# A change to a kernel

A Trainium2 kernel in Tile. Each change is traced through the code before it is run; then its result is given, and at the end why.

## The inputs

From the reference program:

~~~python
D_MODEL = 2048
BATCH = 1
SEQ = 256
DEPTH = 1
CHUNK = 64
MIX_W = D_MODEL // 2
N_BRANCH = 3
LRU_W = MIX_W
LRU_BLOCKS = 16
LRU_BW = LRU_W // LRU_BLOCKS
CONV_W = 4
LRU_C = 8.0
ATT_HEADS = 8
ATT_HD = MIX_W // ATT_HEADS
ATT_LEFT_CHUNKS = 8
ATT_BAND = (ATT_LEFT_CHUNKS + 1) * CHUNK
MAX_REL = 128
N_REL = 2 * MAX_REL + 1
SSM_W = MIX_W
SSM_GROUP = 16
SSM_G = SSM_W // SSM_GROUP
SSM_P = 64
FFN_HIDDEN = -(-8 * D_MODEL // (3 * 256)) * 256
IN_SPLITS = [LRU_W, LRU_W, MIX_W, MIX_W, MIX_W, SSM_W]
IN_W = sum(IN_SPLITS) + N_BRANCH * D_MODEL
NORM_EPS = 1e-6
MASK_VALUE = -1e30
kernel_name = "hybrid_gated_lru_chunkattn_s5_encoder"
~~~

The reference program's inputs, by name, type and shape:

~~~text
x: float32 [1, 256, 2048]
norm_mix_g: float32 [1, 2048]
w_in: float32 [1, 2048, 12288]
gate_bias: float32 [1, 3, 2048]
lru_conv_w: float32 [1, 4, 1024]
lru_conv_b: float32 [1, 1024]
lru_wa: float32 [1, 16, 64, 64]
lru_ba: float32 [1, 1024]
lru_wx: float32 [1, 16, 64, 64]
lru_bx: float32 [1, 1024]
lru_lambda: float32 [1, 1024]
attn_rel_bias: float32 [1, 8, 257]
ssm_a_re: float32 [1, 64, 64]
ssm_a_im: float32 [1, 64, 64]
ssm_b_re: float32 [1, 64, 64, 16]
ssm_b_im: float32 [1, 64, 64, 16]
ssm_c_re: float32 [1, 64, 16, 64]
ssm_c_im: float32 [1, 64, 16, 64]
ssm_d: float32 [1, 1024]
ssm_log_step: float32 [1, 64]
ssm_w_glu: float32 [1, 1024, 2048]
w_branch: float32 [1, 3, 1024, 2048]
w_out: float32 [1, 2048, 2048]
norm_ffn_g: float32 [1, 2048]
w_ffn_gate: float32 [1, 2048, 5632]
w_ffn_up: float32 [1, 2048, 5632]
w_ffn_down: float32 [1, 5632, 2048]
norm_final_g: float32 [2048]
~~~

## The kernel

This version passes the check below. Parts that the changes do not touch are left out, as marked.

~~~python
import math
from contextlib import ExitStack
import numpy as np
import concourse.bass as bass
import concourse.tile as tile
from concourse import mybir
from concourse._compat import with_exitstack
F32 = mybir.dt.float32
F32R = mybir.dt.float32r
BF16 = mybir.dt.bfloat16
I32 = mybir.dt.int32
AF = mybir.ActivationFunctionType
ALU = mybir.AluOpType
AX = mybir.AxisListType
P = 128
S = 256
D = 2048
KT = D // P
MW = 1024
HID = 5632
NH = 8
EPS = 1e-6
MASK = -1e30
UK = 2
RAWB = 4
LEAD = 5
PARTB = 3
AHEAD = 2
WARM = 9
NORM_STEP = 13
ROOM = 0.4
LO_WEIGHT = 1.22
ROOM_ACT = 1.5
W_AP = 0.2
W_MIN = 0.15
MAGIC = 12582912.0
LOG2E = 1.4426950408889634
LN2_HI = 0.693359375
LN2_LO = -2.12194440e-4
TWO_PI = 2.0 * math.pi
# ... lines 41 to 43 left out
SIN_S = 6.283185005187988
RB_EXT = 384
C_ID = 0
C_IOTA = 128
C_BM = 384
C_CM = 386
C_HPI = 390
C_TINY = 391
C_N = 392
R_G1, R_G2, R_CW, R_CB, R_BA, R_BX, R_LAM, R_D, R_S5 = 0, 16, 32, 64, 72, 80, 88, 96, 104
R_N = 200
class Meter:
    def __init__(self, eng, load, key, weigh):
        self._eng, self._load, self._key, self._weigh = eng, load, key, weigh
    def __getattr__(self, name):
        fn = getattr(self._eng, name)
        def call(*args, **kw):
            self._load[self._key] += self._weigh(name, args, kw)
            return fn(*args, **kw)
        return call
def _free(ap):
    n = 1
    for s in ap.shape[1:]:
        n *= s
    return n
def _weigh_vec(name, args, kw):
    n = _free(args[0]) / 960.0
    per = {"tensor_scalar": 0.55, "tensor_copy": 0.8, "memset": 0.55, "tensor_tensor_scan": 2.0}.get(name, 1.0)
    if name in ("tensor_scalar", "scalar_tensor_tensor") and not isinstance(args[2], float):
        return W_AP + n
    return W_MIN + per * n
def _weigh_act():
    tables = {AF.Exp: {0}, AF.Tanh: {0, 11}, AF.Gelu_apprx_tanh: {11}, AF.Sin: {9}, AF.Sqrt: {3}}
    now = [3]
    def weigh(name, args, kw):
        if name == "dma_start":
            return 0.05
        w = 0.2 + _free(args[0]) / 1200.0
        if name == "activation":
            need = tables.get(args[2])
            if need and now[0] not in need:
                now[0] = min(need)
                w += 0.3
            if "accum_out" in kw:
                w += 0.1
        return w
    return weigh
def _weigh_pe(name, args, kw):
    n = _free(args[0])
    return 0.109 if name == "transpose" else (0.2267 if n == 512 else 0.0009 * n + 0.02)
@with_exitstack
def trunk(
# ... lines 96 to 98 left out
):
    nc = tc.nc
    ctx.enter_context(tc.manual_schedule())
    state = {"done": 0}
    load = {"vec": 0.0, "act": 0.0, "pe": 0.0}
    vec = Meter(nc.vector, load, "vec", _weigh_vec)
    act = Meter(nc.scalar, load, "act", _weigh_act())
    pe = Meter(nc.tensor, load, "pe", _weigh_pe)
    pool = nc.gpsimd
    x, out, w_in, w_glu, w_out = x[0], out[0], w_in[0], ssm_w_glu[0], w_out[0]
    w_gate, w_up, w_down = w_ffn_gate[0], w_ffn_up[0], w_ffn_down[0]
    const = ctx.enter_context(tc.tile_pool(name="const", bufs=1))
    wp = ctx.enter_context(tc.tile_pool(name="wp", bufs=3))
    big = ctx.enter_context(tc.tile_pool(name="big", bufs=1))
    tp = ctx.enter_context(tc.tile_pool(name="tp", bufs=2))
    pm = ctx.enter_context(tc.tile_pool(name="pm", bufs=4, space=bass.MemoryType.PSUM))
    ps = ctx.enter_context(tc.tile_pool(name="ps", bufs=2, space=bass.MemoryType.PSUM))
    taken = {"sm": -9}
    def sm(name):
        taken["sm"] = state["done"]
        return ps.tile([P, 512], F32, tag="sm", name=name, bufs=2)
    def sm_free():
        while state["done"] < taken["sm"] + 1:
            yield None
    xa = big.tile([P, 2, D], F32, tag="A", name="xa")
    xf = big.tile([P, KT, S], F32, tag="B", name="xf")
    cst = const.tile([P, C_N], F32, name="cst")
    prm = const.tile([P, R_N], F32, name="prm")
    warm = tp.tile([P, 512], BF16, tag="t", name="warm")
    wsc = const.tile([P, 1], F32, name="wsc")
    pool.memset(warm, 0.0)
    pool.memset(wsc, 1.0)
    wps = sm("warm_ps")
    for _ in range(WARM):
        pe.matmul(wps, warm[:, :P], warm, start=True, stop=True)
    ident = cst[:, C_ID:C_ID + P]
    iota = cst[:, C_IOTA:C_IOTA + S]
    g1 = prm[:, R_G1:R_G1 + KT]
    def split(dst_hi, dst_lo, src, scale=None):
        if scale is None:
            act.copy(dst_hi, src)
            vec.tensor_sub(dst_lo, src, dst_hi.bitcast(F32))
        else:
            act.activation(dst_hi, src, AF.Identity, scale=scale)
            vec.scalar_tensor_tensor(dst_lo, src, scale, dst_hi.bitcast(F32), ALU.mult, ALU.subtract)
    def rstd_of(dst, ss, scr):
        v, t = scr[:, 0:2], scr[:, 2:4]
        vec.tensor_scalar(v, ss, 1.0 / D, EPS, ALU.mult, ALU.add)
        act.activation(t, v, AF.Sqrt)
        vec.reciprocal(dst, t)
        vec.tensor_mul(t, dst, dst)
        vec.tensor_mul(t, t, v)
        vec.tensor_scalar(t, t, -0.5, 1.5, ALU.mult, ALU.add)
        vec.tensor_mul(dst, dst, t)
    def expacc(dst, src, tmp):
        xc, kf, r = (tmp[:, i] for i in range(3))
        ki = tmp[:, 3].bitcast(I32)
        vec.tensor_scalar(xc, src, -104.0, 89.0, ALU.max, ALU.min)
        vec.tensor_scalar(kf, xc, LOG2E, MAGIC, ALU.mult, ALU.add)
        vec.tensor_scalar(kf, kf, MAGIC, None, ALU.subtract)
        vec.scalar_tensor_tensor(r, kf, -LN2_HI, xc, ALU.mult, ALU.add)
        vec.scalar_tensor_tensor(r, kf, -LN2_LO, r, ALU.mult, ALU.add)
        vec.tensor_scalar(ki, kf, 127.0, 0.0, ALU.add, ALU.max)
        vec.tensor_scalar(ki, ki, 23, None, ALU.logical_shift_left)
        yield 0
        vec.tensor_scalar(xc, r, 1.0 / 5040, None, ALU.mult)
        for c in (720, 120, 24, 6, 2, 1):
            vec.scalar_tensor_tensor(xc, xc, 1.0 / c, r, ALU.add, ALU.mult)
        vec.tensor_scalar(xc, xc, 1.0, None, ALU.add)
        vec.tensor_mul(dst, xc, ki.bitcast(F32))
        yield 0
    steps = []
    raws, his, los = {}, {}, {}
    on_load, on_step, place = {}, {}, {}
    late, late_pe = {}, {}
    def later(n, fn):
        late.setdefault(state["done"] + n, []).append(fn)
    def later_pe(n, fn):
        late_pe.setdefault(state["done"] + n, []).append(fn)
    def add_job(src, kt, c0, body, pre=None):
        for k0 in range(0, kt, UK):
            steps.append((src, k0, c0, body, kt, pre if k0 == 0 else None))
    def load_unit(i):
        if i >= len(steps):
            return
        if i in on_load:
            on_load[i]()
        src, k0, c0 = steps[i][:3]
        raw = wp.tile([P, UK, 512], F32, tag="raw", name="raw", bufs=RAWB)
        raws[i] = raw
        if i > 1:
            nc.sync.dma_start(
                raw, src[k0 * P:(k0 + UK) * P, c0:c0 + 512].rearrange("(k p) n -> p k n", p=P))
        else:
            for kk in range(UK):
                if i == 0:
                    nc.sync.dma_start(xf[:, kk, :], x_fm[:, kk, :])
                nc.sync.dma_start(raw[:, kk, :], src[(k0 + kk) * P:(k0 + kk + 1) * P, c0:c0 + 512])
    def hi_part(i, kk=slice(None)):
        if i >= len(steps):
            return
        if i not in his:
            if i in place:
                his[i], los[i] = place[i]()
            else:
                his[i] = wp.tile([P, UK, 512], F32R, tag="hi", name="hi", bufs=PARTB)
                los[i] = wp.tile([P, UK, 512], F32R, tag="lo", name="lo", bufs=PARTB)
        act.copy(his[i][:, kk, :], raws[i][:, kk, :])
    def lo_part(i, kk=slice(None)):
        if i < len(steps):
            vec.tensor_sub(los[i][:, kk, :], raws[i][:, kk, :], his[i][:, kk, :].bitcast(F32))
    def as_body(get_x, evac):
        acc = {}
        def body(i, k0, kt):
            xh, xl = get_x()
            if k0 == 0:
                for h in range(2):
                    acc[h] = pm.tile([P, 512], F32, tag="mm", name="mm")
            hi, lo = his.pop(i), los.pop(i)
            raws.pop(i)
            for kk in range(UK):
                k = k0 + kk
                for h in range(2):
                    hs = slice(h * P, (h + 1) * P)
                    pe.matmul(acc[h], xh[:, k, hs], hi[:, kk, :], start=k == 0, stop=False)
                    pe.matmul(acc[h], xl[:, k, hs], hi[:, kk, :], start=False, stop=False)
                    pe.matmul(acc[h], xh[:, k, hs], lo[:, kk, :], start=False, stop=k == kt - 1)
            if k0 + UK == kt:
                evac(dict(acc))
        return body
    xth = big.tile([P, KT, S], F32R, tag="TH", name="xth")
    xtl = big.tile([P, KT, S], F32R, tag="TL", name="xtl")
    def transpose_tokens(src, kt0, name):
        t = sm(name)
        for i in range(2):
            for h in range(2):
                pe.transpose(t[:, i * S + h * P:i * S + (h + 1) * P], src(h, kt0 + i), ident)
        return t
    def load_x(c):
        if c > 0:
            nc.sync.dma_start(xf[:, 2 * c:2 * c + 2, :], x_fm[:, 2 * c:2 * c + 2, :])
    def load_xa(i):
        h, q = divmod(i, 2)
        nc.sync.dma_start(xa[:, h, q * MW:(q + 1) * MW], x[h * P:(h + 1) * P, q * MW:(q + 1) * MW])
    def prep_x(c):
        for k in (2 * c, 2 * c + 1):
            split(xth[:, k, :], xtl[:, k, :], xf[:, k, :], g1[:, k:k + 1])
    mix = ctx.enter_context(ExitStack())
    mx = mix.enter_context(tc.tile_pool(name="mx", bufs=1))
    ss = const.tile([P, 2], F32, name="ss")
    scr = const.tile([P, 4], F32, name="scr")
    rstd = const.tile([P, 2], F32, name="rstd")
    ssx = const.tile([P, 2, 2], F32, name="ssx")
    def x_square(i):
        h, q = divmod(i, 2)
        junk = mx.tile([P, MW], F32, tag="bd", name="junk")
        act.activation(junk, xa[:, h, q * MW:(q + 1) * MW], AF.Square, accum_out=ssx[:, h, q:q + 1])
        if i == 3:
            vec.tensor_reduce(ss, ssx, AX.X, ALU.add)
            rstd_of(rstd, ss, scr)
    u = mx.tile([P, NH, S], F32, name="u")
    yt = {}
    O_LX, O_LG, O_Q, O_K, O_V, O_U, O_G = 0, 1024, 2048, 3072, 4096, 5120, 6144
    ready = set()
    def proj_job(off, evac, pre=None):
        def when_normed(acc):
            later(max(1, NORM_STEP + 1 - state["done"]), lambda: evac(acc))
        add_job(w_in, KT, off, as_body(lambda: (xth, xtl), when_normed), pre)
    def fm_evac(name, dst):
        def evac(acc):
            t = tp.tile([P, 2, 512], F32, tag="t", name="tm")
            for h in range(2):
                act.activation(t[:, h, :], acc[h], AF.Identity, scale=rstd[:, h:h + 1])
            def turn():
                for m in (0, 2):
                    tt = transpose_tokens(lambda h, k: t[:, h, k * P:(k + 1) * P], m, "fm_ps")
                    later(1, lambda m=m, tt=tt: act.copy(dst(m), tt.rearrange("p (k s) -> p k s", k=2)))
                later(2, lambda: ready.add(name))
            later_pe(1, turn)
        return evac
    for hf in range(2):
        proj_job(O_U + hf * 512, fm_evac(f"u{hf}", lambda m, hf=hf: u[:, 4 * hf + m:4 * hf + m + 2, :]))
    lru = {}
    def lru_dst(hf, i):
        def dst(m):
            if (hf, i) not in lru:
                lru[hf, i] = mx.tile([P, 4, S + 3], F32, tag="m4", name=("xp", "gt")[i], bufs=5)
                if i == 0:
                    pool.memset(lru[hf, i][:, :, 0:3], 0.0)
            t = lru[hf, i]
            return t[:, m:m + 2, 3:] if i == 0 else t[:, m:m + 2, :S]
        return dst
# ... lines 291 to 295 left out
    def gate_jobs(br):
        def bias():
            if br == 0:
                merged[0] = big.tile([P, 2, D], F32, tag="B", name="merged")
                gb[br] = merged[0]
            else:
                gb[br] = big.tile([P, 2, D], F32, tag="A", name=f"gb{br}")
            act.dma_start(gb[br][:, 0, :], gate_bias[0, br].partition_broadcast(P))
        def pre():
            later_pe(3, bias)
        for n in range(4):
            cs = slice(n * 512, (n + 1) * 512)
            def evac(acc, cs=cs):
                g = gb[br]
                for h in (1, 0):
                    vec.scalar_tensor_tensor(g[:, h, cs], acc[h], rstd[:, h:h + 1], g[:, 0, cs], ALU.mult, ALU.add)
                def squash():
                    for h in range(2):
                        act.activation(g[:, h, cs], g[:, h, cs], AF.Tanh, scale=0.5)
                later(1, squash)
            proj_job(O_G + br * D + n * 512, evac, pre if n == 0 else None)
    def branch_jobs(br, need):
        for n in range(4):
# ... lines 319 to 322 left out
            if br == 2:
                def evac_glu(acc, tg=tg):
                    def do():
                        t = tp.tile([P, 2, 512], F32, tag="t", name="tg")
                        for h in range(2):
                            act.activation(t[:, h, :], acc[h], AF.Tanh, scale=0.5)
                        tg[0] = t
                    later(1, do)
                add_job(w_glu, NH, n * 512, as_body(get, evac_glu), pre)
                pre = None
            def evac(acc, n=n, cs=cs, tg=tg):
                def do():
                    g, m = gb[br], merged[0]
# ... lines 336 to 353 left out
    def merged_transposes(n):
        if n == 0:
            mt[0] = (big.tile([P, KT, S], F32R, tag="TH", name="mth"), big.tile([P, KT, S], F32R, tag="TL", name="mtl"))
        mh, ml = mt[0]
        for k0 in (4 * n, 4 * n + 2):
            t = transpose_tokens(lambda h, k: merged[0][:, h, k * P:(k + 1) * P], k0, "mt_ps")
            v = t.rearrange("p (k s) -> p k s", k=2)
            later(1, lambda k0=k0, v=v: split(mh[:, k0:k0 + 2, :], ml[:, k0:k0 + 2, :], v))
# ... lines 362 to 364 left out
    def qkv_dst(nm, hf):
        def dst(m):
            if (nm, hf) not in qkv:
                qkv[nm, hf] = mx.tile([P, 4, S], F32, tag="m4", name=nm, bufs=5)
            return qkv[nm, hf][:, m:m + 2, :]
        return dst
    for hf in range(2):
        for nm, off in (("q", O_Q), ("k", O_K)):
            proj_job(off + hf * 512, fm_evac(f"{nm}{hf}", qkv_dst(nm, hf)))
        def evac_v(acc, hf=hf):
            qkv["v", hf] = mx.tile([P, 2, 512], F32, tag="m4", name="v", bufs=5)
            for h in range(2):
                act.activation(qkv["v", hf][:, h, :], acc[h], AF.Identity, scale=rstd[:, h:h + 1])
            later(1, lambda: ready.add(f"v{hf}"))
# ... lines 379 to 383 left out
    def gen_lru():
        lam = prm[:, R_LAM:R_LAM + 8]
        lp = const.tile([P, 9, 8], F32, name="lp")
        ab, e, s, s2, pl, sp2, sp4n, hba, hbx = (lp[:, i, :] for i in range(9))
        vec.scalar_tensor_tensor(ab, lam, -1.0, lam, ALU.mult, ALU.min)
        yield from expacc(e, ab, const.tile([P, 4, 8], F32, name="ea"))
# ... lines 390 to 406 left out
        lt = big.tile([P, 4, 4, S], F32, tag="A", name="lt")
        for hf in range(2):
            bd = mx.tile([P, 2, 4, P], F32, tag="bd", name="bd")
# ... lines 410 to 414 left out
            xc = mx.tile([P, 4, S + 3], F32, tag="m4", name="xc", bufs=5)[:, :, :S]
# ... lines 416 to 421 left out
            for m in range(4):
                j = 4 * hf + m
                def col(r):
                    return prm[:, r + j:r + j + 1]
                for c in range(1, 4):
# ... lines 427 to 475 left out
            if hf == 0:
                while "s5prep" not in ready:
                    yield None
                yt[0] = tuple(mx.tile([P, NH, S], F32R, tag=f"y{i}", name=f"ya{i}") for i in range(2))
# ... lines 480 to 483 left out
    def gen_att():
        while "q0" not in ready:
            yield None
        rbs = mx.tile([NH, RB_EXT], F32, tag="pt", name="rbs", bufs=2)
# ... lines 488 to 494 left out
        first = True
        for hf in range(2):
            bt = mx.tile([P, 2, 4, P], F32, tag="bd", name="bt")
# ... lines 498 to 504 left out
            if first:
                yt[1] = tuple(mx.tile([P, NH, S], F32R, tag=f"y{i}", name=f"yb{i}") for i in range(2))
                first = False
            q, k, v = (qkv[n, hf] for n in "qkv")
            for pr in range(2):
                s = mx.tile([P, 2, 384], F32, tag="s", name="s")
                st = mx.tile([P, 3, 2, 2], F32, tag="st", name="st", bufs=2)
# ... lines 512 to 553 left out
                for i in range(2):
                    pt = mx.tile([P, 384], F32, tag="pt", name="pt", bufs=2)
# ... lines 556 to 576 left out
    sbc, sbu = (tc.dram_tile([2, NH, P, S], F32R, name=f"s5_{n}") for n in "bu")
    def to_scratch(dst, b0, src):
        st = mx.tile([P, 2, 2, S], F32R, tag="T2", name="stage")
        act.copy(st[:, 0], src)
        yield 0
        vec.tensor_sub(st[:, 1], src, st[:, 0].bitcast(F32))
        yield 1
        for i in range(2):
            pool.dma_start(dst[i, b0:b0 + 2].rearrange("b p s -> p b s"), st[:, i])
        yield 1
    def load_bc(b):
        bc = mx.tile([P, 2, 4, S], F32R, tag="bc", name="bc")
        for i, src, order in ((0, sbc, (0, 0, 1)), (1, sbu, (0, 1, 0))):
            for k, part in enumerate(order):
                pool.dma_start(bc[32 * k:32 * k + 32, i], src[part, b].rearrange("(j p) s -> p j s", p=32))
        return bc
    def gen_s5():
        ci = mx.tile([P, 2, 32, 16], F32, tag="y0", name="s5ci")
        bt = mx.tile([P, NH, S], F32, tag="y1", name="s5bt")
        act.dma_start(ci, ssm_c)
        act.dma_start(bt, ssm_b)
        sp = mx.tile([P, 11, 32], F32, name="s5par")
# ... lines 599 to 601 left out
        tmp = mx.tile([P, 4, 32], F32, tag="T1", name="eb", bufs=2)
# ... lines 603 to 617 left out
        act.activation(w0, f, AF.Sin, scale=SIN_S)
# ... lines 619 to 638 left out
        tmp = mx.tile([P, 2, 32, 16], F32, tag="bc", name="s5ct")
        co = mx.tile([P, 2, 32, 16], F32, name="s5co")
# ... lines 641 to 668 left out
        for b in range(NH):
            ct = mx.tile([P, 2, 4, 2, 16], F32, tag="ct", name="ct")
# ... lines 671 to 675 left out
            for sb in range(2):
# ... lines 677 to 683 left out
                t1 = mx.tile([P, 2, 512], F32, tag="T1", name="t1", bufs=2)
                t2 = mx.tile([P, 2, 512], F32, tag="T2", name="t2")
# ... lines 686 to 716 left out
    def gen_tab():
# ... lines 718 to 720 left out
        for s in range(16):
            while s5["tab"] < s - 1:
                yield None
            cs_ = mx.tile([P, 2, S], F32, tag="cs", name="cs", bufs=2)
            q = mx.tile([P, 2, S], F32, tag="sn", name="sn", bufs=2)
            mg = mx.tile([P, 2, S], F32, tag="mg", name="mg", bufs=2)
# ... lines 727 to 739 left out
    def gen_bu():
        bc = s5["load"]
        for s in range(16):
# ... lines 743 to 747 left out
            pt = ps.tile([P, 2, 512], F32, tag="bu", name="bu", bufs=1)
            for i in range(2):
                jj = 2 * sb + i
                for r in range(2):
                    pe.matmul(pt[:, r, i * S:(i + 1) * S], bc[:96, 0, jj, r * P:(r + 1) * P], bc[:96, 1, jj, :],
                              start=True, stop=True)
            yield 1
            s5["bu"][s] = pt
            if sb == 1 and b < 7:
                yield 1
                while f"u{(b + 1) // 4}s" not in ready:
                    yield None
                bc = load_bc(b + 1)
                yield 4
    def gen_yc():
        while "br1" not in ready:
            yield None
        yield 1
        yt[2] = tuple(mx.tile([P, NH, S], F32R, tag=f"y{i}", name=f"yc{i}") for i in range(2))
        for b in range(0, NH, 2):
# ... lines 768 to 770 left out
            act.activation(u[:, b:b + 2], u[:, b:b + 2], AF.Gelu_apprx_tanh)
            act.copy(yt[2][0][:, b:b + 2], u[:, b:b + 2])
            yield 0
            vec.tensor_sub(yt[2][1][:, b:b + 2], u[:, b:b + 2], yt[2][0][:, b:b + 2].bitcast(F32))
            yield 0
    ORDER = ("bu", "tab", "lru", "att", "s5", "yc")
    bgs = {"tab": gen_tab(), "lru": gen_lru(), "att": gen_att(), "s5": gen_s5(), "yc": gen_yc()}
    held = {}
    def bg_turn(end):
        while load["vec"] + LO_WEIGHT < end + ROOM and load["act"] < end + ROOM_ACT:
            for name in ORDER:
                if name not in bgs or held.get(name, 0) > state["done"]:
                    continue
                h = next(bgs[name], "end")
                if h == "end":
                    del bgs[name]
                elif h is None or h > 0:
                    held[name] = state["done"] + (h or 1)
                if h is not None:
                    break
            else:
                return
    def drain(name):
        names = {"lru": ("lru",), "att": ("att",), "s5": ("s5", "tab", "bu", "yc")}[name]
        while any(n in bgs for n in names):
            taken["sm"] = -9
            for n in ORDER:
                if n in names and n in bgs and next(bgs[n], "end") == "end":
                    del bgs[n]
    for c in range(8):
        on_load[c] = lambda c=c: load_x(c)
    for i in range(4):
        on_load[8 + i] = lambda i=i: load_xa(i)
        on_step[NORM_STEP - 3 + i] = lambda i=i: x_square(i)
    def load_params():
        nc.sync.dma_start(cst, consts)
        nc.sync.dma_start(prm[:, R_G2:], params[:, R_G2:])
    on_load[12] = load_params
    fx = {}
    ss4 = const.tile([P, 2, 4], F32, name="ss4")
    rstd2 = const.tile([P, 2], F32, name="rstd2")
    def after_mix():
        mix.close()
        fp = ctx.enter_context(tc.tile_pool(name="fp", bufs=1))
        fx["fp"] = fp
        fx["h2"] = tuple(fp.tile([P, KT, S], F32R, tag=t, name=t) for t in ("h2h", "h2l"))
        def residual():
            fx["x2"] = big.tile([P, 2, D], F32, tag="A", name="x2")
            act.dma_start(fx["x2"], x.rearrange("(h p) d -> p h d", p=P))
        later_pe(2, residual)
    for n in range(4):
        cs = slice(n * 512, (n + 1) * 512)
        def evac_out(acc, n=n, cs=cs):
            def add():
                x2 = fx["x2"]
                for h in range(2):
                    vec.scalar_tensor_tensor(x2[:, h, cs], acc[h], 0.5, x2[:, h, cs], ALU.mult, ALU.add)
                later(1, square)
                later_pe(1, turn)
            def square():
                sq = tp.tile([P, 2, 512], F32, tag="t", name="sq")
                for h in range(2):
                    act.activation(sq[:, h, :], fx["x2"][:, h, cs], AF.Square, accum_out=ss4[:, h, n:n + 1])
                if n == 3:
                    def norm():
                        vec.tensor_reduce(ss, ss4, AX.X, ALU.add)
                        rstd_of(rstd2, ss, scr)
                    later(1, norm)
            def turn():
                for k0 in (4 * n, 4 * n + 2):
                    t = transpose_tokens(lambda h, k: fx["x2"][:, h, k * P:(k + 1) * P], k0, "h2_ps")
                    def parts(k0=k0, t=t):
                        h2h, h2l = fx["h2"]
                        for i in range(2):
                            split(h2h[:, k0 + i, :], h2l[:, k0 + i, :], t[:, i * S:(i + 1) * S],
                                  prm[:, R_G2 + k0 + i:R_G2 + k0 + i + 1])
                    later(1, parts)
            later(1, add)
        add_job(w_out, KT, n * 512, as_body(lambda: mt[0], evac_out), after_mix if n == 0 else None)
    sq3 = const.tile([P, 2, 4], F32, name="sq3")
    at = {}
    parts = ((0, 6), (6, 11))
    def load_gain():
        fx["gf"] = big.tile([P, 2, D], F32, tag="B", name="gf")
        act.dma_start(fx["gf"][:, 0, :], norm_final_g.partition_broadcast(P))
    def ffn_up(part, n, n0):
        sg = {}
        def evac_gate(acc):
            def do():
                t = fx["fp"].tile([P, 2, 512], F32, tag="sg", name="sg", bufs=2)
                for h in range(2):
                    act.activation(t[:, h, :], acc[h], AF.Silu, scale=rstd2[:, h:h + 1])
                sg[0] = t
            later(1, do)
        def evac_up(acc):
            kb = 4 * (n - n0)
            def do():
                if n == n0:
                    at[part] = tuple(fx["fp"].tile([P, 24, S], F32R, tag=f"at{i}", name=f"at{i}") for i in range(2))
                t = sg[0]
                for h in range(2):
                    vec.scalar_tensor_tensor(t[:, h, :], acc[h], rstd2[:, h:h + 1], t[:, h, :], ALU.mult, ALU.mult)
                later_pe(1, turn)
            def turn():
                for k0 in (0, 2):
                    tt = transpose_tokens(lambda h, k: sg[0][:, h, k * P:(k + 1) * P], k0, "at_ps")
                    v = tt.rearrange("p (k s) -> p k s", k=2)
                    ks = slice(kb + k0, kb + k0 + 2)
                    later(1, lambda ks=ks, v=v: split(at[part][0][:, ks, :], at[part][1][:, ks, :], v))
            later(1, do)
        add_job(w_gate, KT, n * 512, as_body(lambda: fx["h2"], evac_gate),
                (lambda: later_pe(2, load_gain)) if n == 0 else None)
        add_job(w_up, KT, n * 512, as_body(lambda: fx["h2"], evac_up))
    for part, (n0, n1) in enumerate(parts):
        for n in range(n0, n1):
            ffn_up(part, n, n0)
        for c in range(4):
            cs = slice(c * 512, (c + 1) * 512)
            src, kt = w_down[n0 * 512:n1 * 512], 4 * (n1 - n0)
            if part == 1 and c == 3:
                break
            def evac_down(acc, part=part, c=c, cs=cs):
                def add():
                    x2 = fx["x2"]
                    for h in range(2):
                        vec.tensor_add(x2[:, h, cs], x2[:, h, cs], acc[h])
                    if part == 1:
                        later(1, square)
                def square():
                    x2 = fx["x2"]
                    sq = tp.tile([P, 2, 512], F32, tag="t", name="sq")
                    for h in range(2):
                        act.activation(sq[:, h, :], x2[:, h, cs], AF.Square, accum_out=sq3[:, h, c:c + 1])
                    later(1, scale)
                def scale():
                    x2 = fx["x2"]
                    for h in range(2):
                        vec.tensor_mul(x2[:, h, cs], x2[:, h, cs], fx["gf"][:, 0, cs])
                        if c == 2:
                            vec.tensor_reduce(sq3[:, h, 3:4], sq3[:, h, 0:3], AX.X, ALU.add)
                            vec.tensor_scalar(sq3[:, h, 3:4], sq3[:, h, 3:4], 1.0 / D, EPS, ALU.mult, ALU.add)
                later(1, add)
            add_job(src, kt, c * 512, as_body(lambda part=part: at[part], evac_down))
    rstd3 = const.tile([P, 2], F32, name="rstd3")
    scr3 = const.tile([P, 2, 4], F32, name="scr3")
    kept = []
    n_res = 8 // UK
    base = len(steps)
    def resident(i):
        q = i // n_res
        if i % n_res == 0:
            pool_, tags = ((big, ("TH", "TL")), (fx["fp"], ("h2h", "h2l")))[q]
            kept.append(tuple(pool_.tile([P, 8, 512], F32R, tag=t, name="res") for t in tags))
        return tuple(t[:, (i % n_res) * UK:(i % n_res + 1) * UK, :] for t in kept[q])
    for i in range(2 * n_res):
        place[base + i] = lambda i=i: resident(i)
    units = []
    cs3 = slice(1536, 2048)
    def finish(h, acc):
        x2 = fx["x2"]
        xv = x2[:, h, cs3]
        sq = tp.tile([P, 2, 512], F32, tag="t", name="sq")
        v, t, w, v2 = (scr3[:, h, i:i + 1] for i in range(4))
        fin = tp.tile([P, 512], F32, tag="t", name="fin")
        for q, vq in ((0, v), (1, v2)):
            qs = slice(q * S, (q + 1) * S)
            vec.tensor_add(xv[:, qs], xv[:, qs], acc[:, qs])
            act.activation(sq[:, 0, qs], xv[:, qs], AF.Square, accum_out=vq)
        vec.tensor_scalar(t, v, 1.0 / D, sq3[:, h, 3:4], ALU.mult, ALU.add)
        vec.tensor_mul(fin[:, :S], xv[:, :S], fx["gf"][:, 0, 1536:1536 + S])
        vec.scalar_tensor_tensor(v, v2, 1.0 / D, t, ALU.mult, ALU.add)
        act.activation(t, v, AF.Sqrt)
        vec.tensor_mul(fin[:, S:], xv[:, S:], fx["gf"][:, 0, 1536 + S:2048])
        r = rstd3[:, h:h + 1]
        vec.reciprocal(r, t)
# ... lines 946 to 948 left out
        o = out[h * P:(h + 1) * P, :]
        for on_act, xs, c0 in ((False, x2[:, h, :512], 0), (True, x2[:, h, 1024:1536], 1024),
                               (False, x2[:, h, 512:1024], 512), (True, fin, 1536)):
            if on_act:
                act.activation(xs, xs, AF.Identity, scale=r)
            else:
                vec.tensor_scalar(xs, xs, r, None, ALU.mult)
            nc.sync.dma_start(o[:, c0:c0 + 512], xs)
    def last_body(i, k0, kt):
        ah, al = at[1]
        n0 = len(units)
        units.extend((his[i][:, kk, :], los[i][:, kk, :]) for kk in range(UK))
        todo = [(0, k) for k in range(n0, len(units))]
        if len(units) == kt:
            todo += [(1, k) for k in range(kt)]
        for h, k in todo:
            if k == 0:
                last_acc[h] = pm.tile([P, 512], F32, tag="mm", name="mm")
            hi, lo = units[k]
            hs = slice(h * P, (h + 1) * P)
            pe.matmul(last_acc[h], ah[:, k, hs], hi, start=k == 0, stop=False)
            pe.matmul(last_acc[h], al[:, k, hs], hi, start=False, stop=False)
            pe.matmul(last_acc[h], ah[:, k, hs], lo, start=False, stop=k == kt - 1)
            if k == kt - 1:
                finish(h, last_acc[h])
    last_acc = {}
    add_job(src, kt, 1536, last_body, lambda: act.activation(wsc, cst[:, C_HPI:C_HPI + 1], AF.Sqrt))
    nc.sync.dma_start(prm[:, :R_G2], params[:, :R_G2])
    act.activation(wsc, wsc, AF.Sqrt)
    for i in range(LEAD):
        load_unit(i)
    for i in range(AHEAD):
        for kk in range(UK):
            k = UK * i + kk
            split(xth[:, k, :], xtl[:, k, :], xf[:, k, :], g1[:, k:k + 1])
            hi_part(i, kk)
            lo_part(i, kk)
    for d in range(len(steps)):
        state["done"] = d
        src, k0, c0, body, kt, pre = steps[d]
        for key in ("vec", "act"):
            load[key] = max(load[key], load["pe"])
        load_unit(d + LEAD)
        if d + AHEAD < 8:
            prep_x(d + AHEAD)
        hi_part(d + AHEAD)
        if pre is not None:
            pre()
        if d in on_step:
            on_step[d]()
        for fn in late.pop(d, ()):
            fn()
        body(d, k0, kt)
        for fn in late_pe.pop(d, ()):
            fn()
        if d > NORM_STEP:
            bg_turn(load["pe"])
        lo_part(d + AHEAD)
_INS = ["x", "w_in", "gate_bias", "attn_rel_bias", "ssm_w_glu", "w_branch", "w_out",
        "w_ffn_gate", "w_ffn_up", "w_ffn_down", "norm_final_g"]
def _laid_out(inp):
    cols = lambda a: np.asarray(a).reshape(-1, P).T
    step = np.repeat(np.asarray(inp["ssm_log_step"])[0].reshape(32, 2), 64, axis=1)
    params = np.concatenate([cols(a) for a in (
        inp["norm_mix_g"], inp["norm_ffn_g"], inp["lru_conv_w"], inp["lru_conv_b"], inp["lru_ba"], inp["lru_bx"],
        inp["lru_lambda"], inp["ssm_d"], inp["ssm_a_re"], inp["ssm_a_im"], step)], axis=1)
    bd = np.zeros((2, 64, 2, 2, 4, 2, 64), np.float32)
    for i, w in enumerate((inp["lru_wa"], inp["lru_wx"])):
        w = np.asarray(w)[0].reshape(2, 4, 2, 64, 64)
        for e in range(2):
            bd[e, :, :, i, :, e, :] = w[:, :, e].transpose(2, 0, 1, 3)
    ssm_b = np.zeros((8, 4, 2, 16, 2, 2, 64), np.float32)
    ssm_c = np.zeros((2, 64, 2, 32, 16), np.float32)
    for i in range(2):
        b = np.asarray(inp[("ssm_b_re", "ssm_b_im")[i]])[0].reshape(8, 4, 2, 64, 16)
        c = np.asarray(inp[("ssm_c_re", "ssm_c_im")[i]])[0].reshape(32, 2, 16, 64)
        for g in range(2):
            ssm_b[:, :, g, :, i, g, :] = b[:, :, g].transpose(0, 1, 3, 2)
            ssm_c[g, :, i] = c[:, g].transpose(2, 0, 1)
    ssm_b = ssm_b.reshape(8, P, S).transpose(1, 0, 2)
    x_fm = np.asarray(inp["x"])[0].T.reshape(KT, P, S).transpose(1, 0, 2)
    return {"x_fm": x_fm, "params": params, "lru_bd": bd.reshape(P, 2, 2, 4, P), "ssm_b": ssm_b,
            "ssm_c": ssm_c.reshape(P, 2, 32, 16), "consts": _consts()}
def _consts():
    c = np.zeros((P, C_N), np.float32)
    c[:, C_ID:C_ID + P] = np.eye(P, dtype=np.float32)
    c[:, C_IOTA:C_IOTA + S] = np.arange(S, dtype=np.float32) - S // 2
    p = np.arange(P)
    for g in range(2):
        c[:, C_BM + g] = p // 64 == g
        c[:, C_CM + g] = (p // 16) % 2 == g
        c[:, C_CM + 2 + g] = -((p // 16) % 2 == g).astype(np.float32)
    c[:, C_HPI] = math.pi / 2
    c[:, C_TINY] = 1e-34
    return c
def kernel(**inputs):
    import concourse.bacc as _bacc
    import concourse.tile as _tile
    from concourse.bass_utils import run_bass_kernel_spmd as _run
    nc = _bacc.Bacc("TRN2", target_bir_lowering=False, num_devices=1)
    arrays, args = {}, []
    extra = _laid_out(inputs)
    for name in _INS + list(extra):
        a = np.ascontiguousarray(extra[name] if name in extra else inputs[name])
        arrays[f"in_{name}"] = a
        args.append(nc.dram_tensor(f"in_{name}", a.shape, mybir.dt.from_np(a.dtype), kind="ExternalInput").ap())
    args.append(nc.dram_tensor("out_0", (1, S, D), F32, kind="ExternalOutput").ap())
    with _tile.TileContext(nc, schedule_with_timeline_sim=True) as tc:
        trunk(tc, *args)
    r = _run(nc, [arrays], core_ids=[0])
    return r.results[0]["out_0"]
~~~

## The check

Each version is built for the chip and then run in the instruction-level simulator with its race detector on. The run must end, and the outputs must be finite and agree with the reference within bounds. A version can fail by a data race, a semaphore race, a deadlock, NaN or inf, wrong values, a read of memory that it has not written, or a refusal by the build. The simulator fills memory that was never written with NaN and refuses most reads of bytes that still belong to an earlier tile. Tile gives a tile its slot at its first write; tiles of one tag take their slots in the order in which the code first writes them, while other ready work may be reordered; a deadlock over slots is found when the kernel is built. The race detector takes semaphore waits and drains, with what follows from them, as order. Queue order serves between TensorE's matmuls and transposes, except in the row-tile case below; on another engine it does not order a compute instruction's write after an earlier compute instruction's read, whatever the distance. It also counts as data races, when nothing orders them, two engines on one PSUM bank and 32-partition quadrant, reads included; two matmuls from different row tiles of one tiling mode into one bank and quadrant; and two Pool instructions in which different Q7 cores both read or both write the same 16 partitions, the cores being counted from each operand's start partition. A wait on an engine's compute instruction covers its earlier compute instructions. Most reads of SBUF or PSUM bytes last written under another tensor's name are refused, padding included.

## Change 1, to the kernel above

~~~diff
--- before.py
+++ after.py
@@ -28,6 +28,7 @@
 AHEAD = 2
 WARM = 9
 NORM_STEP = 13
+NQ = 2
 ROOM = 0.4
 LO_WEIGHT = 1.22
 ROOM_ACT = 1.5
@@ -170,6 +171,7 @@
     steps = []
     raws, his, los = {}, {}, {}
     on_load, on_step, place = {}, {}, {}
+    paired = {}
     late, late_pe = {}, {}
     def later(n, fn):
         late.setdefault(state["done"] + n, []).append(fn)
@@ -183,6 +185,8 @@
             return
         if i in on_load:
             on_load[i]()
+        if i in paired:
+            return
         src, k0, c0 = steps[i][:3]
         raw = wp.tile([P, UK, 512], F32, tag="raw", name="raw", bufs=RAWB)
         raws[i] = raw
@@ -203,9 +207,14 @@
             else:
                 his[i] = wp.tile([P, UK, 512], F32R, tag="hi", name="hi", bufs=PARTB)
                 los[i] = wp.tile([P, UK, 512], F32R, tag="lo", name="lo", bufs=PARTB)
-        act.copy(his[i][:, kk, :], raws[i][:, kk, :])
+        if i in paired:
+            paired[i].high(i)
+        else:
+            act.copy(his[i][:, kk, :], raws[i][:, kk, :])
     def lo_part(i, kk=slice(None)):
-        if i < len(steps):
+        if i in paired:
+            paired[i].low(i)
+        elif i < len(steps):
             vec.tensor_sub(los[i][:, kk, :], raws[i][:, kk, :], his[i][:, kk, :].bitcast(F32))
     def as_body(get_x, evac):
         acc = {}
@@ -818,6 +827,29 @@
             fx["x2"] = big.tile([P, 2, D], F32, tag="A", name="x2")
             act.dma_start(fx["x2"], x.rearrange("(h p) d -> p h d", p=P))
         later_pe(2, residual)
+    def left_sums(k0, t):
+        h2h, h2l = fx["h2"]
+        if k0 == 0:
+            fx["sum"] = big.tile([P, NQ, 2, 4, P], F32R, tag="B", name="lsum")
+            fx["acc"] = fx["fp"].tile([P, 2, 512], F32, name="acc")
+        w = tp.tile([P, 2, 512], F32, tag="t", name="lw")
+        a = w[:, 0, :].rearrange("p (k s) -> p k s", k=2)
+        sf = w[:, 1, :].rearrange("p (i s) -> p i s", i=4)
+        for i in range(2):
+            act.activation(a[:, i], t[:, i * S:(i + 1) * S], AF.Identity, scale=prm[:, R_G2 + k0 + i:R_G2 + k0 + i + 1])
+        a11, a21, a12, a22 = a[:, 0, :P], a[:, 0, P:], a[:, 1, :P], a[:, 1, P:]
+        def sums():
+            act.copy(h2h[:, k0:k0 + 2, :], a)
+            vec.tensor_add(sf[:, 0], a21, a22)
+            vec.tensor_sub(sf[:, 1], sf[:, 0], a11)
+            vec.tensor_sub(sf[:, 2], a11, a21)
+            vec.tensor_sub(sf[:, 3], a12, sf[:, 1])
+            def low():
+                act.copy(fx["sum"][:, k0 // 2, 0], sf)
+                vec.tensor_sub(h2l[:, k0:k0 + 2, :], a, h2h[:, k0:k0 + 2, :].bitcast(F32))
+                vec.tensor_sub(fx["sum"][:, k0 // 2, 1], sf, fx["sum"][:, k0 // 2, 0].bitcast(F32))
+            later(1, low)
+        later(1, sums)
     for n in range(4):
         cs = slice(n * 512, (n + 1) * 512)
         def evac_out(acc, n=n, cs=cs):
@@ -841,6 +873,9 @@
                     t = transpose_tokens(lambda h, k: fx["x2"][:, h, k * P:(k + 1) * P], k0, "h2_ps")
                     def parts(k0=k0, t=t):
                         h2h, h2l = fx["h2"]
+                        if k0 < 2 * NQ:
+                            left_sums(k0, t)
+                            return
                         for i in range(2):
                             split(h2h[:, k0 + i, :], h2l[:, k0 + i, :], t[:, i * S:(i + 1) * S],
                                   prm[:, R_G2 + k0 + i:R_G2 + k0 + i + 1])
@@ -870,20 +905,167 @@
                 t = sg[0]
                 for h in range(2):
                     vec.scalar_tensor_tensor(t[:, h, :], acc[h], rstd2[:, h:h + 1], t[:, h, :], ALU.mult, ALU.mult)
-                later_pe(1, turn)
-            def turn():
-                for k0 in (0, 2):
+                fx["turn"] = turn
+            def turn(k0s=(0, 2)):
+                for k0 in k0s:
                     tt = transpose_tokens(lambda h, k: sg[0][:, h, k * P:(k + 1) * P], k0, "at_ps")
                     v = tt.rearrange("p (k s) -> p k s", k=2)
                     ks = slice(kb + k0, kb + k0 + 2)
                     later(1, lambda ks=ks, v=v: split(at[part][0][:, ks, :], at[part][1][:, ks, :], v))
             later(1, do)
-        add_job(w_gate, KT, n * 512, as_body(lambda: fx["h2"], evac_gate),
-                (lambda: later_pe(2, load_gain)) if n == 0 else None)
+        add_job(w_gate, KT, n * 512, as_body(lambda: fx["h2"], evac_gate))
         add_job(w_up, KT, n * 512, as_body(lambda: fx["h2"], evac_up))
+    class Pair:
+        def __init__(self, n, q, block):
+            self.n, self.q, self.block = n, q, block
+        def load(self, i):
+            if "raw" not in fx:
+                fx["raw"] = big.tile([P, 2, 4, 512], F32, tag="TL", name="praw")
+                fx["mixed"] = big.tile([P, 2, 2, 2, 512], F32R, tag="TH", name="pmix")
+            if not hasattr(self, "raw"):
+                self.first = i
+                fx["turns"] = fx.get("turns", 0) + 1
+                self.raw = fx["raw"][:, fx["turns"] % 2]
+            two = i - self.first
+            for j, src in enumerate((w_gate, w_up) if two == 0 else (w_up, w_gate)):
+                k = 2 * self.q + two
+                nc.sync.dma_start(self.raw[:, 2 * two + j, :], src[k * P:(k + 1) * P, self.n * 512:(self.n + 1) * 512])
+        def mix(self, i):
+            if i == self.first:
+                self.t = [tp.tile([P, 2, 512], F32, tag="t", name="mix")]
+                vec.tensor_sub(self.t[0], self.raw[:, 1:3], self.raw[:, 0:2])
+        def high(self, i):
+            mixed, raw = fx["mixed"], self.raw
+            if i == self.first:
+                act.copy(mixed[:, 0, 0], self.t[0])
+                act.copy(his[i][:, 0, :], raw[:, 0])
+            else:
+                act.copy(mixed[:, 1, 0], self.t[1])
+                act.copy(his[i], raw[:, 2:4])
+        def low(self, i):
+            mixed, raw = fx["mixed"], self.raw
+            if i == self.first:
+                t = tp.tile([P, 2, 512], F32, tag="t", name="mix")
+                self.t.append(t)
+                vec.tensor_sub(t[:, 0], raw[:, 2], self.t[0][:, 0])
+                vec.tensor_sub(t[:, 1], raw[:, 3], t[:, 0])
+                vec.tensor_sub(mixed[:, 0, 1], self.t[0], mixed[:, 0, 0].bitcast(F32))
+                vec.tensor_sub(los[i][:, 0, :], raw[:, 0], his[i][:, 0, :].bitcast(F32))
+            else:
+                vec.tensor_sub(mixed[:, 1, 1], self.t[1], mixed[:, 1, 0].bitcast(F32))
+                vec.tensor_sub(los[i], raw[:, 2:4], his[i].bitcast(F32))
+        def body(self, i, k0, kt):
+            b, q = self.block, self.q
+            mixed, lsum = fx["mixed"], fx["sum"]
+            hi, lo = his.pop(i), los.pop(i)
+            def x(kk, h):
+                return tuple(t[:, 2 * q + kk, h * P:(h + 1) * P] for t in fx["h2"])
+            def s(j):
+                return tuple(lsum[:, q, p, j] for p in range(2))
+            def m(t, j):
+                return tuple(mixed[:, t, p, j] for p in range(2))
+            if i == self.first:
+                if q == 0:
+                    b["p5"], b["p1"] = sm("p5"), sm("p1")
+                    b["p67"] = ps.tile([P, 2, 512], F32, tag="bu", name="p67", bufs=1)
+                todo = ((b["p5"], s(0), m(0, 0)), (b["p67"][:, 1], s(2), m(0, 1)),
+                        (b["p1"], x(0, 0), (hi[:, 0], lo[:, 0])))
+            else:
+                if q == 0:
+                    b["d"] = [pm.tile([P, 512], F32, tag="mm", name="mm") for _ in range(4)]
+                d = b["d"]
+                todo = ((b["p67"][:, 0], s(1), m(1, 0)), (d[2], x(1, 1), m(1, 1)),
+                        (d[0], x(1, 0), (hi[:, 1], lo[:, 1])), (d[1], s(3), (hi[:, 0], lo[:, 0])))
+            for j, (acc, (xh, xl), (wh, wl)) in enumerate(todo):
+                pe.matmul(acc, xh, wh, start=q == 0, stop=False)
+                pe.matmul(acc, xl, wh, start=False, stop=False)
+                pe.matmul(acc, xh, wl, start=False, stop=q == NQ - 1 and (j == 0 or i == self.first))
+    def ffn_block(part, n, n0):
+        b = {}
+        order = "p0 p0 g p1 p1 u u g g g g g u u u u".split()
+        nxt = {"g": 2 * NQ, "u": 2 * NQ}
+        last = {c: max(i for i, o in enumerate(order) if o == c) for c in "gu"}
+        seen = set()
+        def classic(col, first, final):
+            def body(i, k0, kt):
+                xh, xl = fx["h2"]
+                hi, lo = his.pop(i), los.pop(i)
+                raws.pop(i)
+                for kk in range(UK):
+                    k = k0 + kk
+                    for h in range(2):
+                        acc = b["d"][2 * h + col]
+                        hs = slice(h * P, (h + 1) * P)
+                        pe.matmul(acc, xh[:, k, hs], hi[:, kk, :], start=first and col == 1 and h == 1 and kk == 0,
+                                  stop=False)
+                        pe.matmul(acc, xl[:, k, hs], hi[:, kk, :], start=False, stop=False)
+                        pe.matmul(acc, xh[:, k, hs], lo[:, kk, :], start=False,
+                                  stop=final and kk == UK - 1)
+                if final:
+                    later(1, silu if col == 0 else product)
+            return body
+        def silu():
+            t = b["sg"]
+            for h in range(2):
+                vec.tensor_add(t[:, h, :], t[:, h, :], b["d"][2 * h])
+                act.activation(t[:, h, :], t[:, h, :], AF.Silu, scale=rstd2[:, h:h + 1])
+        def product():
+            t, u = b["sg"], fx["acc"]
+            for h in range(2):
+                vec.tensor_add(u[:, h, :], u[:, h, :], b["d"][2 * h + 1])
+            for h in range(2):
+                vec.scalar_tensor_tensor(t[:, h, :], u[:, h, :], rstd2[:, h:h + 1], t[:, h, :], ALU.mult, ALU.mult)
+            fx["turn"] = turn
+            if n == n0 + parts[part][1] - parts[part][0] - 1:
+                later_pe(1, fx.pop("turn"))
+        def turn(k0s=(0, 2)):
+            kb = 4 * (n - n0)
+            if n == n0:
+                at[part] = tuple(fx["fp"].tile([P, 24, S], F32R, tag=f"at{i}", name=f"at{i}") for i in range(2))
+            for k0 in k0s:
+                tt = transpose_tokens(lambda h, k: b["sg"][:, h, k * P:(k + 1) * P], k0, "at_ps")
+                v = tt.rearrange("p (k s) -> p k s", k=2)
+                ks = slice(kb + k0, kb + k0 + 2)
+                later(1, lambda ks=ks, v=v: split(at[part][0][:, ks, :], at[part][1][:, ks, :], v))
+        def sum1():
+            t, u = fx["fp"].tile([P, 2, 512], F32, tag="sg", name="sg", bufs=2), fx["acc"]
+            b["sg"] = t
+            act.copy(t[:, 0], b["p1"])
+            vec.tensor_add(u[:, 0], t[:, 0], b["p67"][:, 0])
+        def sum2():
+            t, u = b["sg"], fx["acc"]
+            vec.tensor_add(t[:, 1], u[:, 0], b["p67"][:, 1])
+            vec.tensor_add(u[:, 0], u[:, 0], b["p5"])
+        def sum3():
+            vec.tensor_add(fx["acc"][:, 1], b["sg"][:, 1], b["p5"])
+        for i, o in enumerate(order):
+            pre = None
+            if i == 0:
+                def pre():
+                    t = fx.pop("turn", None)
+                    for m, fn in enumerate((sum1, sum2, sum3)):
+                        later(5 + m, fn)
+                    if t is not None:
+                        later_pe(7, lambda: t((0,)))
+                        later_pe(8, lambda: t((2,)))
+            if o[0] == "p":
+                if i in (0, 3):
+                    pair = Pair(n, int(o[1]), b)
+                paired[len(steps)] = pair
+                steps.append((None, 0, 0, pair.body, KT, pre))
+            else:
+                col = "gu".index(o)
+                k0 = nxt[o]
+                nxt[o] += 2
+                first = o not in seen
+                seen.add(o)
+                steps.append(((w_gate, w_up)[col], k0, n * 512, classic(col, first, i == last[o]), KT, pre))
     for part, (n0, n1) in enumerate(parts):
         for n in range(n0, n1):
-            ffn_up(part, n, n0)
+            if n == 0:
+                ffn_up(part, n, n0)
+            else:
+                ffn_block(part, n, n0)
         for c in range(4):
             cs = slice(c * 512, (c + 1) * 512)
             src, kt = w_down[n0 * 512:n1 * 512], 4 * (n1 - n0)
@@ -910,7 +1092,8 @@
                             vec.tensor_reduce(sq3[:, h, 3:4], sq3[:, h, 0:3], AX.X, ALU.add)
                             vec.tensor_scalar(sq3[:, h, 3:4], sq3[:, h, 3:4], 1.0 / D, EPS, ALU.mult, ALU.add)
                 later(1, add)
-            add_job(src, kt, c * 512, as_body(lambda part=part: at[part], evac_down))
+            add_job(src, kt, c * 512, as_body(lambda part=part: at[part], evac_down),
+                    (lambda: later_pe(2, load_gain)) if part == 1 and c == 0 else None)
     rstd3 = const.tile([P, 2], F32, name="rstd3")
     scr3 = const.tile([P, 2, 4], F32, name="scr3")
     kept = []
@@ -989,6 +1172,8 @@
         for key in ("vec", "act"):
             load[key] = max(load[key], load["pe"])
         load_unit(d + LEAD)
+        if d + LEAD + 1 in paired:
+            paired[d + LEAD + 1].load(d + LEAD + 1)
         if d + AHEAD < 8:
             prep_x(d + AHEAD)
         hi_part(d + AHEAD)
@@ -1004,6 +1189,8 @@
         if d > NORM_STEP:
             bg_turn(load["pe"])
         lo_part(d + AHEAD)
+        if d + AHEAD + 1 in paired:
+            paired[d + AHEAD + 1].mix(d + AHEAD + 1)
 _INS = ["x", "w_in", "gate_bias", "attn_rel_bias", "ssm_w_glu", "w_branch", "w_out",
         "w_ffn_gate", "w_ffn_up", "w_ffn_down", "norm_final_g"]
 def _laid_out(inp):
~~~

### Trace

1. The diff in order.
- `NQ = 2`, and a dict `paired`.
- `load_unit` returns early for paired steps. `hi_part` and `lo_part` dispatch to `high` and `low`.
- `left_sums`: `lsum` [P,2,2,4,128] in big tag B, `acc` in fp, `lw` in tp tag t. `parts` calls it for k0 = 0 and 2.
- `ffn_up`: `do` now sets `fx["turn"] = turn` in place of `later_pe(1, turn)`; `turn` takes `k0s`.
- `Pair`: `praw` in tag TL, `pmix` in TH, both sm banks, the bu pair of banks, and four mm banks.
- `ffn_block`: 16 steps per block, `sg` tiles (bufs=2), and `at0`/`at1`.
- n = 0 keeps `ffn_up`; n = 1..10 use `ffn_block`.
- `load_gain` moves to the first down job of part 1.
- The main loop adds `load` at d+LEAD+1 and `mix` at d+AHEAD+1.

2. Is the algebra right? `load` gives raw = (b11, b12, b22, b21), so `raw[:, 1:3] - raw[:, 0:2]` = (T1, T3) with T1 = b12-b11 and T3 = b22-b12. `low` makes T2 = b22-T1 and b21-T2 = -T4. `left_sums` makes S1 = a21+a22, S2 = S1-a11, S3 = a11-a21, S4 = a12-S2. The products are p5 = S1·T1, p67[0] = S2·T2, p67[1] = S3·T3, p1 = a11·b11, d[0] = a12·b21, d[1] = S4·b22, d[2] = -a22·T4. `sum1` to `sum3` form P1, P1+P6, +P7 and +P5 in the four places that `silu` and `product` complete. This is the Winograd form, and the signs agree.

3. Do the order string and the flags cover K? Indices 0,1 are p0; 2 is g; 3,4 are p1; 5,6 are u; 7..11 are g; 12..15 are u. Each column has six classic steps of two tiles plus four paired tiles, which is 16. d[0..2] start at index 1 with `start=q == 0`. d[3] starts at index 5 through `first and col == 1 and h == 1 and kk == 0`. Index 2 adds only to d[0] and d[2], both already started.

4. Are the pair buffers written before they are read? With first step f, raw half 0 loads at step f-6 and half 1 at f-5. `mix(f)` runs at the end of f-3, `high(f)` at f-2, and `low(f)` at the end of f-2, which writes t[1]. `high(f+1)` at f-1 reads t[1]. The second pair has f+3, so its `mix` comes at the end of step f, after the first pair's last use of its tiles. Two t slots suffice.

5. Space, in bytes per partition. fp: 32768 (h2) + 49152 (at) + 8192 (sg) + 4096 (acc) = 94208. big: 65536. wp: 16384+12288+12288 = 40960. tp: 8192. Printed const tiles, padded to 32: 1568+800+288+128 plus ten small ones at 32 = 3104. The total is 212000 against 212992 (208 KiB, which the Trainium skill's SBUF page gives as roughly the usable size). The printed tiles fit; left-out const tiles cannot be counted.

6. PSUM: mm 4 + sm 2 + bu 2 = 8 banks. Block 1's four d tiles need the gate and up accumulators of n = 0 released. Their last readers come no later than `do` at the block's first step D1, and d is first written at D1+1. Vector operations there take one PSUM input each, as the PSUM page of the Trainium skill requires.

7. When is `turn` handed over? In the main loop the order is `if pre is not None: pre()`, then `on_step`, then `for fn in late.pop(d, ())`. The up job of n = 0 ends at D1-1 and `evac_up` calls `later(1, do)`, so `do` runs from `late[D1]`. Block 1's `pre` runs earlier in that same step: `t = fx.pop("turn", None)` yields None. Only afterwards does `do` set `fx["turn"]` to the turn of n = 0.

8. Next trip: D2 = D1+16. Block 1's final u body is at D1+15, and `later(1, ... product)` places `product` in `late[D2]`. Block 2's `pre` at D2 precedes it and pops the turn of n = 0. Then `product` stores the turn of n = 1. So these turns are one whole block late. The turn of n = 0 is queued for D2+7 and D2+8 by `later_pe(7, ...)` and `later_pe(8, ...)`.

9. Do two sg slots carry that delay? Tile 1 is n = 0's sg, written in `evac_gate`, still to be read by the transposes at D2+7 and D2+8. Tile 2 is block 1's sg, first written at D1+5, whose turn is later still. Tile 3 is block 2's sg, first written by `act.copy(t[:, 0], b["p1"])` in `sum1` at D2+5. With `bufs=2`, tile 3 needs the slot of tile 1 or tile 2, and neither has had its last read.

10. Can the transposes run ahead and free tile 1? They write `at_ps` through `sm`, also two slots, both held by block 2's p5 and p1. p1 is released only by the copy in `sum1`, which is the blocked write. p5 is released by `sum2` and `sum3`, which need `acc` and sg results from that same tile 3. So sg tile 3 waits for the transposes, the transposes wait for an sm slot, and the sm slots wait for tile 3. The cycle closes independently of engine timing.

11. Does a drain or another pop break it? The only other pop is in `product` for `n == n0 + parts[part][1] - parts[part][0] - 1`, at the last block of a part. There the value just stored is popped. At n = 5 that assignment also overwrites the stored turn of n = 4, so its 4 k-tiles of `at` would never be written. That is a second fault, but it comes after block 2.

12. The remaining places. `lsum` takes B after the merged transposes. `gf` takes B only in part 1's first down job, after the last pair. `praw` and `pmix` follow the last w_out readers of TL and TH, and `resident` comes at the end. `lw` tiles are written at `parts`, last read two steps later, and eight steps lie between w_out jobs. None of these fails earlier.

13. Weighing: the lost turn of n = 4 would leave unwritten `at` columns to be read, but the slot cycle at block 2 is met first and is certain on every schedule. Slot allocation cannot complete, so a deadlock found while building is the forecast.

Verdict before the run: it deadlocks (chance of passing: 4 in 100).

### Result

The version deadlocked.

~~~text
DeadlockException: Deadlock detected!
Tile sg_7816 (needed by I-7817, InstTensorCopy from kernel.py::63) is waiting for a slot of tag 'sg' (without tag= or offset=, a tile's tag is its name) of pool 'fp' (bufs=2); all of that tag's slots are held by sg_7231, sg_7495.
Tile raw_7832 (needed by I-7833, InstDMACopy from kernel.py::194) is waiting for a slot of tag 'raw' (without tag= or offset=, a tile's tag is its name) of pool 'wp' (bufs=4); all of that tag's slots are held by raw_7758, raw_7778, raw_7793, raw_7811.
If the tiles on a line above must be live at the same time, raise bufs= for their tag or give some of them another tag.
  line 1243, in kernel: with _tile.TileContext(nc, schedule_with_timeline_sim=True) as tc:
~~~

## Trying a fix

Steps 7 to 10 found it: `sg_7816` is block 2's tile in `sum1`, `sg_7231` and `sg_7495` the tiles of n = 0 and block 1, and `raw_7832` stalls behind. The repair must look the turn up when it runs. The same hand-over hides another slip: `turn` for n = 6, called twice, would allocate `at[1]` twice.

~~~diff
--- before.py
+++ after.py
@@ -1021,5 +1021,5 @@
         def turn(k0s=(0, 2)):
             kb = 4 * (n - n0)
-            if n == n0:
+            if n == n0 and 0 in k0s:
                 at[part] = tuple(fx["fp"].tile([P, 24, S], F32R, tag=f"at{i}", name=f"at{i}") for i in range(2))
             for k0 in k0s:
@@ -1043,10 +1043,9 @@
             if i == 0:
                 def pre():
-                    t = fx.pop("turn", None)
                     for m, fn in enumerate((sum1, sum2, sum3)):
                         later(5 + m, fn)
-                    if t is not None:
-                        later_pe(7, lambda: t((0,)))
-                        later_pe(8, lambda: t((2,)))
+                    if n > n0:
+                        later_pe(7, lambda: fx["turn"]((0,)))
+                        later_pe(8, lambda: fx.pop("turn")((2,)))
             if o[0] == "p":
                 if i in (0, 3):
~~~

At step 7 of a block the stored turn is the preceding block's, so its sg slot is free before the next block needs it, and `sum3` has released p5 by then. No turn is overwritten; n = 6 skips, because n = 5's turn was popped by `product`. `at[1]` is allocated once. No tile or byte is added. The remaining risks are the tight space total with left-out const tiles, and value bounds for the Winograd sums. Chance of passing: 85 in 100.

The patched version passed the check.

The run confirms both hunks together; neither was run alone, and the patched version was not run on a chip. The patch cures the fault for the check. It gives up nothing of the change: the transposes now come 7 and 8 steps into the following block, by the change's own counts, where the failed version had them one block later. The pass also answers the forecast's two remaining risks, space and value bounds, for the checked run.

## Why change 1 failed

The rule comes from the message: a tile waits until a slot of its tag is released. The kernel before the change was protected by `later_pe(1, turn)`, which queued each turn by its own count, with no shared `fx["turn"]` between.

The rule of the `at[1]` fault lies in the code: each call of `tile()` makes a new tile, so tiles that several calls of `turn` fill have to be made once. Before, `evac_up` made them once, in `do`.

On a chip. The build stops while the instructions are being ordered, so no program exists and nothing reaches a chip.

The trace in hindsight. The forecast was right, by the right cause. Step 7 decided it, by placing `pre()` before `late.pop`; steps 8 to 10 carried it to the `sg` and `sm` slots. The message does not name the `sm` slots. Step 11's second fault, the lost turn of n = 4, is absent from the patched version, which pops that turn at step 8 of block 5; n = 9 was lost in the same way. The trace missed another: `if n == n0:` ran for both `t((0,))` and `t((2,))` at n = 6, making a new `at[1]` pair the second time, so the first two k-tiles stayed in the old pair (not run). `if n == n0 and 0 in k0s:` removes it. Step 5's sum, 212000, recounts correctly; left-out const tiles stayed open there.

To carry over. When a deferred callback hands over work through a shared slot such as `fx["turn"]`, check whether the consumer's pop runs before or after that callback within the same step, then count how many tiles of the tag stay live if it slips one round.
